# Start-up of the prompt path: x loaded in four column quarters, first weight slot loaded and split earlier, chunk 0 rounded straight from PSUM, PE warm-up matmuls, reordered first input chunks

A Trainium2 kernel in raw Bass, reviewed for correctness before it was run.

## The reference

~~~python
import jax, jax.numpy as jnp
from jax import lax
import numpy as np
D_MODEL = 1024
BATCH = 1
SEQ = 512
DEPTH = 1
DEC_BATCH = 8
DEC_SEQ = 1
PAST_LEN = 1024
PAGE_SIZE = 128
MIX_WIDTH = D_MODEL
MLA_WIDTH = D_MODEL // 2
POOL_WIDTH = MIX_WIDTH - MLA_WIDTH
MLA_HEADS = 4
V_HEAD = MLA_WIDTH // MLA_HEADS
QK_NOPE = 128
QK_ROPE = 64
Q_LORA = 384
KV_LORA = 256
MLA_SCALE = (QK_NOPE + QK_ROPE) ** -0.5
Q_BLOCK = 128
POOL_WINDOWS = (2, 4, 8, 16)
POOL_GROUPS = len(POOL_WINDOWS)
POOL_GROUP_W = POOL_WIDTH // POOL_GROUPS
POOL_STATE = max(POOL_WINDOWS) - 1
N_MEM = 256
MEM_HEADS = 4
MEM_HEAD_DIM = D_MODEL // MEM_HEADS
MEM_SCALE = MEM_HEAD_DIM ** -0.5
D_FF = -(-8 * D_MODEL // (3 * 256)) * 256
IN_WIDTH = Q_LORA + KV_LORA + QK_ROPE + POOL_WIDTH
ROPE_THETA = 10000.0
EPS = 1e-6
kernel_name = "hymba_mla_pool_memxattn_step"
def rmsnorm(x, g):
    xf = x.astype(jnp.float32)
    y = xf * lax.rsqrt(jnp.mean(xf * xf, -1, keepdims=True) + EPS)
    return (y * g.astype(jnp.float32)).astype(x.dtype)
def rope_tables(pos):
    half = QK_ROPE // 2
    inv = jnp.power(ROPE_THETA, -(jnp.arange(half, dtype=jnp.float32) / half))
    ang = pos.astype(jnp.float32)[:, None] * inv[None, :]
    return jnp.cos(ang), jnp.sin(ang)
def apply_rope(x, cos, sin):
    xf = x.astype(jnp.float32)
    x1, x2 = xf[..., : QK_ROPE // 2], xf[..., QK_ROPE // 2:]
    return jnp.concatenate([x1 * cos - x2 * sin, x1 * sin + x2 * cos], -1).astype(x.dtype)
def mixer_inputs(h, pos, w_in, q_norm, w_uq, kv_norm, w_uk):
    B, T = h.shape[:2]
    u = h @ w_in
    i0, i1, i2 = Q_LORA, Q_LORA + KV_LORA, Q_LORA + KV_LORA + QK_ROPE
    cq, ckv, kr, up = u[..., :i0], u[..., i0:i1], u[..., i1:i2], u[..., i2:]
    q = (rmsnorm(cq, q_norm) @ w_uq).reshape(B, T, MLA_HEADS, QK_NOPE + QK_ROPE)
    cos, sin = rope_tables(pos)
    q_rope = apply_rope(q[..., QK_NOPE:], cos[:, None, :], sin[:, None, :])
    q_lat = jnp.einsum('bthn,rhn->bthr', q[..., :QK_NOPE], w_uk)
    c = rmsnorm(ckv, kv_norm)
    k_rope = apply_rope(kr, cos, sin)
    return q_lat, q_rope, c, k_rope, up
def mla_scores(q_lat, q_rope, c, k_rope):
    s = jnp.einsum('bthr,bsr->bhts', q_lat, c).astype(jnp.float32)
    s = s + jnp.einsum('bthp,bsp->bhts', q_rope, k_rope).astype(jnp.float32)
    return s * MLA_SCALE
def mla_attend_prompt(q_lat, q_rope, c, k_rope):
    B, T = q_lat.shape[:2]
    nb = T // Q_BLOCK
    kpos = jnp.arange(T)
    ql = q_lat.reshape(B, nb, Q_BLOCK, MLA_HEADS, KV_LORA).transpose(1, 0, 2, 3, 4)
    qr = q_rope.reshape(B, nb, Q_BLOCK, MLA_HEADS, QK_ROPE).transpose(1, 0, 2, 3, 4)
    qpos = jnp.arange(T).reshape(nb, Q_BLOCK)
    def block(args):
        qlb, qrb, qp = args
        s = mla_scores(qlb, qrb, c, k_rope)
        s = jnp.where(kpos[None, :] <= qp[:, None], s, -jnp.inf)
        p = jax.nn.softmax(s, -1).astype(c.dtype)
        return jnp.einsum('bhts,bsr->bthr', p, c)
    o = lax.map(block, (ql, qr, qpos))
    return o.transpose(1, 0, 2, 3, 4).reshape(B, T, MLA_HEADS, KV_LORA)
def mla_attend_sample(q_lat, q_rope, c_past, kr_past, c_new, kr_new):
    T = q_lat.shape[1]
    P = c_past.shape[1]
    s_past = mla_scores(q_lat, q_rope, c_past, kr_past)
    s_new = mla_scores(q_lat, q_rope, c_new, kr_new)
    s_new = jnp.where(jnp.tril(jnp.ones((T, T), bool)), s_new, -jnp.inf)
    p = jax.nn.softmax(jnp.concatenate([s_past, s_new], -1), -1).astype(c_new.dtype)
    return (jnp.einsum('bhts,bsr->bthr', p[..., :P], c_past)
            + jnp.einsum('bhts,bsr->bthr', p[..., P:], c_new))
def pool_mix(xp, prev, pos0, w_pool, pool_scale):
    B, T, C = xp.shape
    P = prev.shape[1]
    buf = jnp.concatenate([prev, xp], 1)
    cs = jnp.concatenate([jnp.zeros((B, 1, C), jnp.float32),
                          jnp.cumsum(buf.astype(jnp.float32), 1)], 1)
    pos = pos0 + jnp.arange(T)
    hi = cs[:, P + 1:P + 1 + T]
    xf = xp.astype(jnp.float32)
    outs = []
    for g, w in enumerate(POOL_WINDOWS):
        sl = slice(g * POOL_GROUP_W, (g + 1) * POOL_GROUP_W)
        lo = cs[:, P + 1 - w:P + 1 - w + T, sl]
        cnt = jnp.minimum(w, pos + 1).astype(jnp.float32)[None, :, None]
        outs.append((hi[..., sl] - lo) / cnt - xf[..., sl])
    m = jnp.stack(outs, 2).astype(xp.dtype)
    y = jnp.einsum('btgc,gcd->btgd', m, w_pool).reshape(B, T, C) * pool_scale
    return y, buf[:, -POOL_STATE:]
def mixer_out(o_lat, pool_y, w_uv, w_out):
    B, T = o_lat.shape[:2]
    o_mla = jnp.einsum('bthr,rhv->bthv', o_lat, w_uv).reshape(B, T, MLA_WIDTH)
    return jnp.concatenate([o_mla, pool_y], -1) @ w_out
def mem_kv(mem, mem_norm, w_mk, w_mv):
    B = mem.shape[0]
    m = rmsnorm(mem, mem_norm)
    return ((m @ w_mk).reshape(B, N_MEM, MEM_HEADS, MEM_HEAD_DIM),
            (m @ w_mv).reshape(B, N_MEM, MEM_HEADS, MEM_HEAD_DIM))
def mem_attend(h, mk, mv, w_xq, w_xo):
    B, T = h.shape[:2]
    q = (h @ w_xq).reshape(B, T, MEM_HEADS, MEM_HEAD_DIM)
    s = jnp.einsum('bthd,bmhd->bhtm', q, mk).astype(jnp.float32) * MEM_SCALE
    p = jax.nn.softmax(s, -1).astype(mv.dtype)
    o = jnp.einsum('bhtm,bmhd->bthd', p, mv).reshape(B, T, MEM_HEADS * MEM_HEAD_DIM)
    return o @ w_xo
def swiglu(h, w_gate, w_up, w_down):
    return (jax.nn.silu(h @ w_gate) * (h @ w_up)) @ w_down
def setup_inputs(seed: int = 0) -> dict:
    key = jax.random.key(seed)
    ks = iter(jax.random.split(key, 40))
    f32 = jnp.float32
    def nrm(shape, scale=1.0):
        return jax.random.normal(next(ks), shape, f32) * scale
    def gain(shape):
        return 1.0 + 0.05 * nrm(shape)
    n_pages = PAST_LEN // PAGE_SIZE
    n_used = DEC_BATCH * n_pages
    n_phys = n_used + max(1, n_used // 4)
    page_table = jax.random.permutation(next(ks), n_phys)[:n_used].reshape(DEC_BATCH, n_pages).astype(jnp.int32)
    L = DEPTH
    return {
        "x_prompt": nrm((BATCH, SEQ, D_MODEL)),
        "x_sample": nrm((DEC_BATCH, DEC_SEQ, D_MODEL)),
        "mem_prompt": nrm((BATCH, N_MEM, D_MODEL)),
        "cache_kv_latent": nrm((L, n_phys, PAGE_SIZE, KV_LORA)),
        "cache_k_rope": nrm((L, n_phys, PAGE_SIZE, QK_ROPE)),
        "cache_pool": nrm((L, DEC_BATCH, POOL_STATE, POOL_WIDTH)),
        "cache_mem_k": nrm((L, DEC_BATCH, N_MEM, MEM_HEADS, MEM_HEAD_DIM)),
        "cache_mem_v": nrm((L, DEC_BATCH, N_MEM, MEM_HEADS, MEM_HEAD_DIM)),
        "page_table": page_table,
        "norm_mix": gain((L, D_MODEL)),
        "w_in": nrm((L, D_MODEL, IN_WIDTH), D_MODEL ** -0.5),
        "q_norm": gain((L, Q_LORA)),
        "w_uq": nrm((L, Q_LORA, MLA_HEADS * (QK_NOPE + QK_ROPE)), Q_LORA ** -0.5),
        "kv_norm": gain((L, KV_LORA)),
        "w_uk": nrm((L, KV_LORA, MLA_HEADS, QK_NOPE), KV_LORA ** -0.5),
        "w_uv": nrm((L, KV_LORA, MLA_HEADS, V_HEAD), KV_LORA ** -0.5),
        "w_pool": nrm((L, POOL_GROUPS, POOL_GROUP_W, POOL_GROUP_W), POOL_GROUP_W ** -0.5),
        "pool_scale": gain((L, POOL_WIDTH)),
        "w_out": nrm((L, MIX_WIDTH, D_MODEL), MIX_WIDTH ** -0.5),
        "norm_x": gain((L, D_MODEL)),
        "mem_norm": gain((L, D_MODEL)),
        "w_xq": nrm((L, D_MODEL, MEM_HEADS * MEM_HEAD_DIM), D_MODEL ** -0.5),
        "w_mk": nrm((L, D_MODEL, MEM_HEADS * MEM_HEAD_DIM), D_MODEL ** -0.5),
        "w_mv": nrm((L, D_MODEL, MEM_HEADS * MEM_HEAD_DIM), D_MODEL ** -0.5),
        "w_xo": nrm((L, MEM_HEADS * MEM_HEAD_DIM, D_MODEL), D_MODEL ** -0.5),
        "norm_ffn": gain((L, D_MODEL)),
        "w_gate": nrm((L, D_MODEL, D_FF), D_MODEL ** -0.5),
        "w_up": nrm((L, D_MODEL, D_FF), D_MODEL ** -0.5),
        "w_down": nrm((L, D_FF, D_MODEL), D_FF ** -0.5),
        "norm_final": gain((D_MODEL,)),
    }
def reference(x_prompt, x_sample, mem_prompt, cache_kv_latent, cache_k_rope, cache_pool,
              cache_mem_k, cache_mem_v, page_table, norm_mix, w_in, q_norm, w_uq, kv_norm,
              w_uk, w_uv, w_pool, pool_scale, w_out, norm_x, mem_norm, w_xq, w_mk, w_mv,
              w_xo, norm_ffn, w_gate, w_up, w_down, norm_final):
    B, T = x_prompt.shape[:2]
    DB, TS = x_sample.shape[:2]
    past = page_table.shape[1] * PAGE_SIZE
    pos_p = jnp.arange(T)
    pos_s = past + jnp.arange(TS)
    xp, xs = x_prompt, x_sample
    kvl_p, kr_p, pool_p, mk_p, mv_p = [], [], [], [], []
    kvl_s, kr_s, pool_s = [], [], []
    for l in range(DEPTH):
        ql, qr, c, kr, up = mixer_inputs(rmsnorm(xp, norm_mix[l]), pos_p, w_in[l], q_norm[l],
                                         w_uq[l], kv_norm[l], w_uk[l])
        o_lat = mla_attend_prompt(ql, qr, c, kr)
        py, pst = pool_mix(up, jnp.zeros((B, POOL_STATE, POOL_WIDTH), up.dtype), 0,
                           w_pool[l], pool_scale[l])
        xp = xp + mixer_out(o_lat, py, w_uv[l], w_out[l])
        mk, mv = mem_kv(mem_prompt, mem_norm[l], w_mk[l], w_mv[l])
        xp = xp + mem_attend(rmsnorm(xp, norm_x[l]), mk, mv, w_xq[l], w_xo[l])
        xp = xp + swiglu(rmsnorm(xp, norm_ffn[l]), w_gate[l], w_up[l], w_down[l])
        kvl_p.append(c); kr_p.append(kr); pool_p.append(pst); mk_p.append(mk); mv_p.append(mv)
        ql, qr, c_n, kr_n, us = mixer_inputs(rmsnorm(xs, norm_mix[l]), pos_s, w_in[l], q_norm[l],
                                             w_uq[l], kv_norm[l], w_uk[l])
        c_past = cache_kv_latent[l][page_table].reshape(DB, past, KV_LORA)
        kr_past = cache_k_rope[l][page_table].reshape(DB, past, QK_ROPE)
        o_lat = mla_attend_sample(ql, qr, c_past, kr_past, c_n, kr_n)
        sy, sst = pool_mix(us, cache_pool[l], past, w_pool[l], pool_scale[l])
        xs = xs + mixer_out(o_lat, sy, w_uv[l], w_out[l])
        xs = xs + mem_attend(rmsnorm(xs, norm_x[l]), cache_mem_k[l], cache_mem_v[l], w_xq[l], w_xo[l])
        xs = xs + swiglu(rmsnorm(xs, norm_ffn[l]), w_gate[l], w_up[l], w_down[l])
        kvl_s.append(c_n); kr_s.append(kr_n); pool_s.append(sst)
    y_prompt = rmsnorm(xp, norm_final)
    y_sample = rmsnorm(xs, norm_final)
    return (y_prompt, y_sample,
            jnp.stack(kvl_p), jnp.stack(kr_p), jnp.stack(pool_p), jnp.stack(mk_p), jnp.stack(mv_p),
            jnp.stack(kvl_s), jnp.stack(kr_s), jnp.stack(pool_s))
_drawn_inputs = setup_inputs
def setup_inputs(seed=0):
    import zlib
    import numpy as np
    out = dict(_drawn_inputs(seed))
    spreads = {}
    factors = {'cache_k_rope': 3.086, 'q_norm': 8.0, 'norm_x': 8.0}
    for name, (base, spread) in spreads.items():
        noise = np.random.default_rng([zlib.crc32(name.encode()), seed]).standard_normal(out[name].shape)
        drawn = base * np.exp(spread * noise) if base else spread * noise
        out[name] = __import__('jax').numpy.asarray(drawn.astype(out[name].dtype))
    for name, factor in factors.items():
        out[name] = (out[name] * factor).astype(out[name].dtype)
    return out
~~~

## The kernel before

This version passed the check below.

Parts that the change does not touch are left out, as marked.

~~~python
from contextlib import ExitStack
import numpy as np
import concourse.bass as bass
from concourse import mybir
F32 = mybir.dt.float32
F32R = mybir.dt.float32r
I32 = mybir.dt.int32
U32 = mybir.dt.uint32
ALU = mybir.AluOpType
ACT = mybir.ActivationFunctionType
AX = mybir.AxisListType.X
P = 128
D = 1024
KD = D // P
TP = 512
NB = 8
T = TP + NB
TH = T // 2
HALF = [(0, TH), (TH, T)]
PROMPT = [(0, TH), (TH, TP)]
NH = 4
QL, KVL, RP, PW = 384, 256, 64, 512
NOPE = 128
QH = NOPE + RP
KQ = QL // P
PAGE, NPG = 128, 8
NPHYS = 80
TPP = PAGE * NPG // P
NMEM = 256
MD = 256
FF = 2816
NF = FF // P
WINDOWS = (2, 4, 8, 16)
NST = 15
EPS = 1e-6
MLA_SCALE = float(QH) ** -0.5
MEM_SCALE = float(MD) ** -0.5
BIG = -3.0e38
G_MIX, G_X, G_FFN, G_FIN, G_MEM, G_PS, G_Q, G_KV = 0, 8, 16, 24, 32, 40, 44, 47
NG = 49
NC_CONST = 3 * P + 2 * T + 4 * 16 + 1 + NB
SQ = 32
RAW, SPL = 2, 3
RING = 7
IN_TILES = [("ckv", 0), ("ckv", 1), ("krx",), ("up", 3), ("up", 2), ("up", 1), ("up", 0), ("cq", 0), ("cq", 1), ("cq", 2)]
S_IN = 0
S_UK = S_IN + 10
S_POOL = S_UK + 1
S_UQ = S_POOL + 1
S_UV = S_UQ + 3
S_OUT0 = S_UV + 1
NFIRST = 6
OUT_ORDER = [6, 0, 1, 2, 3, 4, 5, 7]
MT_AT = 6
S_UVS = S_OUT0 + NFIRST
S_OUT = S_UVS + 1
S_XQ = S_OUT + KD
MEM_TILES = ([("mm", j) for j in range(4)] + [("mv", 0, i) for i in (0, 1)] + [("mm", 4), ("mm", 5)] +
             [("mv", 1, i) for i in (0, 1)] + [("mm", 6), ("mm", 7)] + [("mv", h, i) for h in (2, 3) for i in (0, 1)])
S_MEM = S_XQ + KD
S_XO = S_MEM + len(MEM_TILES)
S_FFN = S_XO + KD
J0 = 3
NSLOT = S_FFN + 2 * J0
Y_GROUP = [(0, 1, 2), (3,), (4,)]
ROW_START = (0, 128, 256, 264, 392)
WB = 4 * P
NPAIR = 8
PAIR_AT = [6, 7, 0, 1, 2, 3, 4, 5]
NPLAIN = 6
BLOCK_K, LATE_K = ((6, 10), (10, 14)), ((14, 18), (18, 22))
DOWN = [("first", q) for q in range(4)] + [(kind, q) for q in range(3) for kind in ("rows", "block")] + [("block", 3), ("rows", 3)]
U_ROWS = NF + 4
U_LAST = NF + len(DOWN) - 1
FIRST_PIECES, LATE_PIECES = ("C0", "C1", "C2", "C3"), ("B11", "B21", "B12", "B22")
LAST_PIECES = ("R0", "R1", "R2", "R3")
WC = 3 * P
# ... lines 78 to 98 left out
SPREADS = [[[(0, 0), (0, 1)], [(0, 2)]], [[(0, 3), (0, 4)], [(0, 5), (0, 6)]],
# ... lines 100 to 103 left out
QBUF = 4
K_SLOT, V_SLOT = [0, 1, 2, 3, 5, 4, 6, 7], [2, 7, 4, 6, 8, 9, 2, 7]
ADDED = {1: 0, 2: 1, 3: 2, 6: 3}
# ... lines 107 to 305 left out
ROOTS = ["n1", "nkv", "nq", "mem", "nxs", "nx", "nf", "nz0", "nz1", "nz2"]
def in_value(m, f):
    return IN_TILES[m] + (f,)
BY_REST = ("kn", "un", "v")
BY_LOW = ("ot", "py", "pt", "uvs", "mt", "xq", "mv", "cpt", "cpv", "cot")
BY_VALUE = {
# ... lines 312 to 318 left out
def build(nc, a, consts, outs):
    (y_p, y_s, o_kvp, o_krp, o_poolp, o_mk, o_mv, o_kvs, o_krs, o_pools) = outs
    BANK, VAL, SPLIT = Order(bank_order()), Order(val_order()), Order(split_order())
    REST = Order(rest_order())
    ctx = ExitStack()
    with ctx:
        base = -(-nc.sbuf_base // 64) * 64
        RB = T * 4
# ... lines 327 to 346 left out
        is_sample = small[:, 4 * 16 + 1:]
        ones = keep("ones", [P])
        fold = keep("fold", [SQ])
        gT = keep("gT", [64])
# ... lines 351 to 378 left out
        b0 = take(16 * RB)
        B_hi = at("B_hi", [KD, T], F32R, b0)
        B_lo = at("B_lo", [KD, T], F32R, b0 + KD * RB)
        a0 = take(16 * RB)
# ... lines 383 to 401 left out
        PB = 10 * P * 4
        PT_hi = [at(f"PT_hi{i}", [10, P], F32R, o) for i, o in enumerate((o_wuk, o_rstd))]
        PT_lo = [at(f"PT_lo{i}", [10, P], F32R, o_wuk + PB * (i + 1)) for i in range(2)]
        o_ring = take(20480)
        x_nat = at("x_nat", [5, D], F32, o_ring)
        up = at("up", [4, NST + T], F32, o_ring)
        ws1 = at("ws1", [NST + T], F32, o_ring + 8576)
# ... lines 409 to 435 left out
        NK = (KVL + RP) // SQ
# ... lines 437 to 443 left out
        CB, RPB = TPP * KVL * 4, TPP * RP * 4
# ... lines 445 to 452 left out
        S = at("S", [TPP, SQ], F32, o_s)
        own_nat = at("own_nat", [KVL], F32, o_s + 1024)
        PT = at("PT", [TPP, NB, NH], F32, o_s + 2048)
        S_part = [at(f"S_part{i}", [TPP * SQ], F32, o_keys + 1024 * i) for i in range(2)]
        o_rows = at("o_rows", [KVL], F32, o_keys + 2048)
        PS = TPP * SQ + NH
# ... lines 459 to 494 left out
        VW = 2 * NH * NB
# ... lines 496 to 500 left out
        q_rows = nc.dram_tensor("q_rows", [NH, NB, MD], F32, kind="Internal").ap()
# ... lines 502 to 532 left out
        QB = 4 * TH * 4
# ... lines 534 to 539 left out
        D_HI = {"11": b0, "12": b0 + QB, "22": b0 + 2 * QB, "S1": b0 + 3 * QB, "S2": b0 + 4 * QB, "S3": b0 + 5 * QB, "S4": b0 + 6 * QB}
        D_SUM = {"S1": b0 + 7 * QB, "S2": o_S, "S4": o_S + QB}
        D_OF = {}
# ... lines 543 to 557 left out
        ps = ctx.enter_context(nc.psum_tensor("ps", [P, 8, 512], F32))
        accO = ps[:, RING]
        accS = ps[:, RING, KVL:KVL + TPP * SQ]
        def sem(name):
            return ctx.enter_context(nc.semaphore(name))
        bank_full = [sem(f"bank_full{i}") for i in range(RING)]
        bank_free = [sem(f"bank_free{i}") for i in range(RING)]
        w_loaded = [sem(f"w_loaded{i}") for i in range(RAW)]
        w_half = [sem(f"w_half{i}") for i in range(RAW)]
        w_hi, w_lo = sem("w_hi"), sem("w_lo")
        val = sem("val")
        hi, lo = sem("hi"), sem("lo")
        rest_hi, rest_left, rest_lo = sem("rest_hi"), sem("rest_left"), sem("rest_lo")
        root = sem("root")
        sums = sem("sums")
        dve_step, act_step, gp_step = sem("dve_step"), sem("act_step"), sem("gp_step")
        ident_in, xs_in, x_squared, n1_set = sem("ident_in"), sem("xs_in"), sem("x_squared"), sem("n1_set")
        x_in = [sem(f"x_in{i}") for i in (0, 1)]
        mix_in = sem("mix_in")
        consts_in, gains_in, wuk_in, cp_in, rope_in, ids_in, mem_in = (
            sem(n) for n in ("consts_in", "gains_in", "wuk_in", "cp_in", "rope_in", "ids_in", "mem_in"))
        ones_set, pads_set = sem("ones_set"), sem("pads_set")
        pm_made = sem("pm_made")
        old_set = sem("old_set")
        rows_known = sem("rows_known")
        c_in = [sem(f"c_in{b}") for b in range(NB)]
        own_set = sem("own_set")
        fold_set = sem("fold_set")
        part_set = sem("part_set")
        folded = sem("folded")
# ... lines 588 to 628 left out
        PT_ROW = [(0, 4), (4, 7), (8, 10), (7, 8)]
        def pt_parts(i):
            cut = [(0, min(i + 1, 3), slice(i, i + 3 * min(i, 2) + 1, 3))]
            return cut + [(3, 4, slice(7, 8))] if i == 3 else cut
        def gain(row):
            return gT[:, row:row + 1]
        def full(eng, key):
# ... lines 636 to 639 left out
        PIECE = Order(weight_pieces())
        def multiplied(eng, name, j):
            eng.wait_ge(product, PIECE[name, j] + 1)
        own_frees, fills = [0] * RING, [0] * RING
        free_count, fill_count = {}, {}
        for n, key in enumerate(bank_order()):
            if key[0] in ("sx", "sy", "sz", "passed", "d") or key[0] == "e":
                continue
            fills[n % RING] += 1
            fill_count[key] = fills[n % RING]
            if key[0] not in BY_LOW + BY_REST and key[0] not in BY_VALUE and key[0] not in ("sc", "xt"):
                own_frees[n % RING] += 1
                free_count[key] = own_frees[n % RING]
        def copied(eng, c):
            if c % 2:
                eng.wait_ge(hi, SPLIT["x1", c] + 1)
            else:
                eng.wait_ge(val, VAL["x1", c] + 1)
        def freed(eng, key):
            if key[0] == "xt":
                copied(eng, key[1])
            elif key[0] in BY_LOW:
                eng.wait_ge(lo, SPLIT[key] + 1)
            elif key[0] in BY_REST:
                eng.wait_ge(rest_lo, REST[key] + 1)
            elif key[0] in BY_VALUE:
                eng.wait_ge(val, VAL[BY_VALUE[key[0]](*key[1:])] + 1)
            elif key[0] == "sc":
                eng.wait_ge(part_set, key[1] + 1)
# ... lines 669 to 778 left out
        S_OF = {1: (S_hi[:, 0], S_lo[:, 0], S_sum[:, 0]), 2: (S_hi[:, 1], S_lo[:, 1], S_sum[:, 1]),
                3: (S_hi[:, 2], S_lo[:, 2], S_sum[:, 2]),
                4: (B_hi[:, 0:4, TH:T], B_lo[:, 0:4, TH:T], xg[:, 0:4, TH:T])}
        A_OF = {n: (B_hi[:, k0:k0 + 4, c0:c1], B_lo[:, k0:k0 + 4, c0:c1], xg[:, k0:k0 + 4, c0:c1])
                for n, k0, (c0, c1) in ((11, 0, HALF[0]), (12, 4, HALF[0]), (22, 4, HALF[1]))}
# ... lines 784 to 802 left out
        Y_SQUARE = Order([(t, 0) for t in range(5)] + [(t, 1) for t in (0, 1, 3, 4)] + [(t, 2) for t in range(5)])
        Y_CUT = 640
# ... lines 805 to 813 left out
        def _(sp):
            def load_w(s):
                k, n, parts = slots[s]
                view = wraw[:, s % RAW, 0:k * n].rearrange("p (k n) -> p k n", k=k)
                if in_halves(s):
                    (_, _, src), = parts
                    sp.wait_ge(w_lo, 2 * (s - RAW) + 1)
                    sp.dma_start(view[:, 0:k // 2, :], src[:, 0:k // 2, :]).then_inc(w_half[s % RAW], 16)
                    sp.wait_ge(w_lo, 2 * (s - RAW + 1))
                    sp.dma_start(view[:, k // 2:k, :], src[:, k // 2:k, :]).then_inc(w_loaded[s % RAW], 16)
                    return
                if s >= RAW:
                    sp.wait_ge(w_lo, 2 * (s - RAW + 1))
                for c0, width, src in parts:
                    sp.dma_start(view[:, :, c0:c0 + width], src).then_inc(w_loaded[s % RAW], 16)
            sp.dma_start(ident[:, :], consts[:, 0:P]).then_inc(ident_in, 16)
            sp.dma_start(x_nat[0:NB, 4, :], a["x_sample"].rearrange("b t d -> (b t) d")).then_inc(xs_in, 16)
            for i in (0, 1):
                half = slice(i * 512, (i + 1) * 512)
                sp.dma_start(x_nat[:, 0:4, half], a["x_prompt"][0].rearrange("(t p) d -> p t d", p=P)[:, :, half]).then_inc(x_in[i], 16)
                load_w(i)
            c = P
            for t, n in ((perm, P), (mask, P)):
                sp.dma_start(t[:, :], consts[:, c:c + n]).then_inc(consts_in, 16)
                c += n
            sp.dma_start(wuk_raw[:, :, :], a["w_uk"][0].rearrange("(k p) h n -> p k (h n)", p=P)).then_inc(wuk_in, 16)
            sp.dma_start(cp_nat[0:NB * NST, :], a["cache_pool"][0].rearrange("b t c -> (b t) c")).then_inc(cp_in, 16)
            load_w(2)
            load_w(3)
            sp.dma_start(rope_c[:, :], consts[:, c:c + T]).then_inc(rope_in, 16)
            sp.dma_start(rope_s[:, :], consts[:, c + T:c + 2 * T]).then_inc(rope_in, 16)
            sp.dma_start(small[:, :], consts[:, c + 2 * T:]).then_inc(rope_in, 16)
            for i in range(NPG):
                rows = slice(i * P // NPG, (i + 1) * P // NPG)
                sp.dma_start(page_ids[rows, :], a["page_table"][:, i:i + 1].rearrange("b o -> o b")
                             .to_broadcast([P // NPG, NB]), allow_slow_non_contiguous=True).then_inc(ids_in, 16)
            sp.dma_start(o_pools[0, :, 0:NST - 1, :], a["cache_pool"][0, :, 1:NST, :]).then_inc(stored, 16)
            for s in range(4, S_OUT + 3):
                load_w(s)
            sp.wait_ge(lo, SPLIT["uvs",] + 1)
            def load_kv(n):
# ... lines 855 to 857 left out
            for s in range(S_OUT + 3, S_XQ + 2):
                load_w(s)
                if s < S_OUT + 5:
                    t = s - S_OUT - 3
# ... lines 862 to 865 left out
            for b in range(3, 7):
                load_kv(b)
                load_w(S_XQ + b - 1)
            for s in range(S_XQ + 6, S_MEM + 2):
                load_w(s)
            for i in range(2, len(MEM_TILES) + 2):
                load_w(S_MEM + i)
                if i == 3:
                    full(sp, ("xq", KD - 1, 1))
# ... lines 875 to 908 left out
            for s in range(S_XO + 2, NSLOT):
                if s == S_XO + 3:
                    full(sp, ("xo", 0, 0))
                    load_b(J0)
                load_w(s)
            for j in range(J0 + 1, U_LAST + 1):
                if j == U_LAST - 1:
                    multiplied(sp, "C3", U_ROWS - 1)
                    sp.dma_start(g_row[:, :], a["norm_final"].rearrange("(o d) -> o d", o=1).to_broadcast([P, D])).then_inc(g_row_in, 16)
                load_b(j)
            for t in (0, 2, 3):
# ... lines 920 to 928 left out
        def _(gp):
            steps, done = [0], [0]
            def step(ins):
                steps[0] += 1
                ins.then_inc(gp_step, 1)
                gp.wait_ge(gp_step, steps[0])
            gp.memset(ones[:, :], 1.0).then_inc(ones_set, 1)
            gp.wait_ge(ones_set, 1)
            def squares(norm, src, chunks, at_, acc=acc, sq=sq, between=None):
                prev = {"nkv": None, "nq": "nkv", "nx": "nq", "nf": "nx"}[norm]
# ... lines 939 to 976 left out
            for n, g in enumerate((3, 2, 1, 0)):
# ... lines 978 to 985 left out
                x, ws = up[:, g, NST:width], ws1[:, NST:width]
                first, last = slice(0, win - 1), slice(TP, T)
                few, sample = sq[:, 0:win - 1], sq[:, 16:16 + NB]
                if n == 0:
# ... lines 990 to 1044 left out
            def broadcast_rows(g):
                for i, members in enumerate(SPREADS[g]):
# ... lines 1047 to 1052 left out
                    rows = q_rows[h0:h0 + 1, b0_:b1_ + 1, :] if h0 == h1 else q_rows[h0:h1 + 1, b0_:b0_ + 1, :]
                    gp.dma_start(q_by[n % QBUF][:, 0:len(members), :], rows.rearrange("h b d -> (h b) d").unsqueeze(0)
                                 .to_broadcast([P, len(members), MD])).then_inc(q_in[n % QBUF], 16)
            def first_rows():
                broadcast_rows(0)
# ... lines 1058 to 1066 left out
        def _(act):
# ... lines 1068 to 1092 left out
                freed(act, ("qt", h))
                act.dma_start(q_rows[h], q_nat[0:NB, h % 2, :]).then_inc(q_out[h], 16)
            def roots(norm, t):
                after(("ms", norm))
                act.activation(t, t, ACT.Sqrt).then_inc(root, 1)
            row = 0
            for name, n in (("norm_mix", 8), ("norm_x", 8), ("norm_ffn", 8), ("norm_final", 8), ("mem_norm", 8),
                            ("pool_scale", 4), ("q_norm", 3), ("kv_norm", 2)):
                g = a[name] if name == "norm_final" else a[name][0]
                act.dma_start(gains[row:row + n, :], g.rearrange("(c p) -> c p", p=P)).then_inc(gains_in if row else mix_in, 16)
                row += n
            def row_square(t):
                for i in (0, 1):
                    act.wait_ge(x_in[i], 16)
                act.activation(x_sq[:, min(t, 2), :], x_nat[:, t, :], ACT.Square, accum_out=n1[:, t:t + 1]).then_inc(x_squared, 1)
            act.wait_ge(n1_set, 1)
            act.activation(y_first[0:1, :], n1_all[0:1, 6:7], ACT.Sqrt).then_inc(root_ready, 1)
            after(("xsg",))
            high(("xs1",), B_hi[:, :, TP:T], xsg)
            for c in range(KD):
                if c % 2:
                    b = accO if c == 5 else full(act, ("xt", c))
                    if c == 5:
                        act.wait_ge(xt5_full, 1)
                    act.activation(xT[:, c, 0:TP], b, ACT.Copy)
                    high(("x1", c), B_hi[:, c, 0:TP], b, gain(G_MIX + c))
                else:
                    after(("x1", c))
                    high(("x1", c), B_hi[:, c, 0:TP], xT[:, c, 0:TP], gain(G_MIX + c))
                if c == 0:
                    split_w(0)
                if c == 3:
                    split_w(1)
                    row_square(0)
                if c == 5:
                    row_square(1)
            row_square(3)
            act.wait_ge(xs_in, 16)
            act.activation(x_sq[0:NB, 3, :], x_nat[0:NB, 4, :], ACT.Square, accum_out=n1[0:NB, 4:5]).then_inc(x_squared, 1)
            after(("ms", "n1"))
            act.activation(n1, n1, ACT.Sqrt).then_inc(root, 1)
            def turned_weights():
                for h in range(NH):
                    frees(act.activation(wukT[:, h, :], full(act, ("wuk", h))[:, 0:KVL], ACT.Copy), ("wuk", h))
                act.wait_ge(consts_in, 32)
                act.activation(copies[:, :, :, :], ident[:, :].rearrange("p (k x) -> p k x", x=SQ).unsqueeze(2)
                               .to_broadcast([P, P // SQ, P // SQ, SQ]), ACT.Copy).then_inc(copies_made, 1)
                act.activation(ident_r[:, :], ident[:, :], ACT.Copy).then_inc(mask_made, 1)
                act.activation(mask_r[:, :], mask[:, :], ACT.Copy, scale=1e-8).then_inc(mask_made, 1)
                act.activation(minus_r[:, :], ident[:, :], ACT.Copy, scale=-1.0).then_inc(mask_made, 1)
            def gained(m):
                for f, (c0, c1) in enumerate(HALF):
                    after(("cq", m, f))
                    high(("cq", m, f), cqg_hi[:, m, c0:c1], cq[:, m, c0:c1], gain(G_Q + m))
            def pooled(g):
                act.wait_ge(pm_made, 4 - g)
# ... lines 1149 to 1174 left out
            def pool_out(g, f):
                c0, c1 = HALF[f]
                high(("py", g, f), A_hi[:, 4 + g, c0:c1], full(act, ("py", g, f))[:, 0:TH], gain(G_PS + g))
            def rotary_raw(p):
                for f, (c0, c1) in enumerate(HALF):
# ... lines 1180 to 1271 left out
            def attended(h):
                act.wait_ge(pv_done, h + 1)
                high(("pv", h), A_hi[:, h, 0:TP], accO)
            value_high(0)
            query_low(3, 1)
# ... lines 1277 to 1285 left out
            for i in range(P // SQ):
                group = slice(SQ * i, SQ * (i + 1))
                ins = act.activation(q_diag_by[group, :, i, :], x[group, 0:NK * NB * NH].rearrange("p (x h) -> p x h", h=NH), ACT.Copy)
                if i < P // SQ - 1:
# ... lines 1290 to 1331 left out
            for n, m in enumerate(OUT_ORDER):
# ... lines 1333 to 1337 left out
                for f, (c0, c1) in enumerate(HALF):
                    after(("xo1", m, f))
                    high(("xo1", m, f), B_hi[:, m, c0:c1], xT[:, m, c0:c1], gain(G_X + m))
                if n == MT_AT - 3:
                    roots("mem", mem_ss[:, 2:4])
                if n == MT_AT:
                    for k in range(4):
                        b = full(act, ("mt", k))
                        act.activation(mT_hi[:, 2 * k, :], b[:, 0:NMEM], ACT.Copy, scale=gain(G_MEM + 2 * k))
                        high(("mt", k), mT_hi[:, 2 * k + 1, :], b[:, NMEM:2 * NMEM], gain(G_MEM + 2 * k + 1))
            for m in range(KD):
                split_w(S_XQ + m + 2)
# ... lines 1350 to 1456 left out
            act.wait_ge(v_used, NB)
            act.activation(co_nat[:, :], accO[:, 0:MD], ACT.Copy).then_inc(co_set, 1)
            high(("cot",), by_chunk(A_hi), by_row(full(act, ("cot",))))
            mixed(3)
# ... lines 1461 to 1470 left out
            for m in range(KD):
                split_w(S_XO + m + 2)
                if m == 3:
                    act.activation(srow[0:1, 15:16], ones[0:1, 0:1], ACT.Sqrt).then_inc(root_ready, 1)
                if m == 4:
                    piece_high("B11", J0)
# ... lines 1477 to 1494 left out
            for j in range(J0):
# ... lines 1496 to 1500 left out
                if j == 0:
                    b = full(act, ("bf",))
                    act.activation(rstd[:, TP:T], accO[:, 0:NB], ACT.Copy)
                    stage(("bf",), rstd[:, 0:TP], b)
                if j == 1:
# ... lines 1506 to 1576 left out
            piece_high("C3", NF)
            act.activation(y_first[0:1, :], ones[0:1, 0:1], ACT.Sqrt).then_inc(root_ready, 1)
            def operand_high(name):
                after(("DS", int(name[1])) if name[0] == "S" else ("h", BLOCK_K[1][1] - 1))
# ... lines 1581 to 1661 left out
            act.wait_ge(last_rows, 1)
            row_squares(3, 2, accO[:, 0:2 * P])
            rooted(1)
            scaled_row(x_row[1], 1, 0)
# ... lines 1666 to 1672 left out
        def _(dve):
# ... lines 1674 to 1717 left out
            dve.wait_ge(ident_in, 16)
            dve.tensor_reduce(fold[:, :], ident[:, :].rearrange("p (g x) -> p x g", x=SQ), AX, ALU.add).then_inc(fold_set, 1)
            value(("gT",), dve.tensor_copy(gT[:, 0:KD], full(dve, ("gain",))[:, 0:KD]))
            b = full(dve, ("xs",))[:, 0:KD * NB].rearrange("p (c n) -> p c n", c=KD)
            own(("gT",))
            value(("xsg",), dve.tensor_tensor(xsg, b, gT[:, G_MIX:G_MIX + KD].unsqueeze(2).to_broadcast([P, KD, NB]), ALU.mult))
            value(("xs1",), dve.tensor_copy(xT[:, :, TP:T], b))
            low(("xs1",), B_lo[:, :, TP:T], xsg, B_hi[:, :, TP:T])
            def copy_x(c):
                value(("x1", c), dve.tensor_copy(xT[:, c, 0:TP], full(dve, ("xt", c))))
            def low_x(c):
                low(("x1", c), B_lo[:, c, 0:TP], xT[:, c, 0:TP], B_hi[:, c, 0:TP], gain(G_MIX + c))
            copy_x(0)
            low_x(0)
            split_w(0)
            copy_x(2)
            low_x(1)
            low_x(2)
            low_x(3)
            split_w(1)
            copy_x(4)
            low_x(4)
            low_x(5)
            copy_x(6)
            low_x(6)
            low_x(7)
            dve.wait_ge(n1_set, 1)
            for i in (0, 1):
                dve.wait_ge(x_in[i], 16)
            dve.tensor_tensor_reduce(x_sq2[:, :], x_nat[:, 2, :], x_nat[:, 2, :], 1.0, 0.0, ALU.mult, ALU.add,
                                     n1[:, 2:3]).then_inc(x_squared, 1)
            dve.wait_ge(x_squared, 5)
            value(("ms", "n1"), dve.tensor_scalar(n1, n1, 1.0 / D, EPS, ALU.mult, ALU.add))
            dve.wait_ge(root, ROOTS.index("n1") + 1)
            step(dve.reciprocal(n1, n1))
            for t in range(4):
                dve.tensor_scalar(n1_diag[:, t, :], ident[:, :], n1[:, t:t + 1], None, ALU.mult)
            value(("n1d",), dve.tensor_scalar(n1_diag_s[0:NB, :], ident[0:NB, 0:NB], n1[0:NB, 4:5], None, ALU.mult))
            def rope(x, dst, rot_key, f, out_key):
                c0, c1 = HALF[f]
# ... lines 1758 to 1779 left out
            def gained(m):
                for f, (c0, c1) in enumerate(HALF):
                    low(("cq", m, f), cqg_lo[:, m, c0:c1], cq[:, m, c0:c1], cqg_hi[:, m, c0:c1], gain(G_Q + m))
            def pooled(g):
                low(("pm", g), pm_lo[g], pm[(3 - g) % 2][:, :], pm_hi[g], 1.0 / WINDOWS[g])
            for m in range(10):
                split_w(S_IN + m + 2)
                if m == 0:
                    b = full(dve, ("bc",))
                    dve.tensor_copy(rstd[:, 0:TP], b)
                    value(("bc",), dve.tensor_copy(rstd[:, TP:T], accO[:, 0:NB]))
                    evicted(0)
                if m:
# ... lines 1793 to 1817 left out
                if m == 6:
                    b = full(dve, ("bk",))
                    settle()
                    for r in (0, 1):
                        value(("c", r, 1), dve.scalar_tensor_tensor(cT[:, r, TP:T], cT[:, r, TP:T], gain(G_KV + r), accO[:, 0:NB],
                                                                    ALU.mult, ALU.mult))
                    for r in (0, 1):
                        value(("c", r, 0), dve.scalar_tensor_tensor(cT[:, r, 0:TP], cT[:, r, 0:TP], gain(G_KV + r), b,
                                                                    ALU.mult, ALU.mult))
                    for r in (0, 1):
# ... lines 1828 to 1838 left out
            for g in (3, 2, 1, 0):
                for f, (c0, c1) in enumerate(HALF):
                    low(("py", g, f), A_lo[:, 4 + g, c0:c1], full(dve, ("py", g, f))[:, 0:TH], A_hi[:, 4 + g, c0:c1],
                        gain(G_PS + g))
            value(("ms", "nq"), dve.tensor_scalar(rq[:, :], full(dve, ("ssq", "nq"))[:, 0:4 + NB], 1.0 / QL, EPS, ALU.mult, ALU.add))
            split_w(S_UQ + 2)
# ... lines 1845 to 1860 left out
            dve.wait_ge(qs_raw, NH)
            value(("qs",), dve.tensor_tensor(qs[:, :, :], qs[:, :, :], rq[:, 4:4 + NB].unsqueeze(1).to_broadcast([P, NH, NB]), ALU.mult))
            us = units()
            def maxes(n):
# ... lines 1865 to 1878 left out
            def over_heads(x):
                return x.unsqueeze(2).to_broadcast([P, NB, NH])
            dve.tensor_tensor(cols[:, 0], qls[:, 0], over_heads(cT[:, 0, TP:T]), ALU.mult)
            dve.tensor_tensor(cols[:, 1], qls[:, 1], over_heads(cT[:, 1, TP:T]), ALU.mult)
# ... lines 1883 to 1895 left out
            def attended(h):
                dve.wait_ge(pv_done, h + 1)
                low(("pv", h), A_lo[:, h, 0:TP], accO, A_hi[:, h, 0:TP])
            def turn_pages(j0, j1):
                dve.transpose(turned_c[:, 0, j0:j1].rearrange("p j k t -> p (j k t)"),
                              past_c[0][:, j0:j1].rearrange("p j r -> p (j r)"))
            def turn_first(part):
                if part == 0:
                    dve.wait_ge(c_in[0], 32)
                    turn_pages(0, 3)
                elif part == 1:
                    turn_pages(3, 6)
                else:
# ... lines 1909 to 1933 left out
            attended(NH - 1)
            groups = [slice(SQ * i, SQ * (i + 1)) for i in range(P // SQ)]
            def gather_rows(column):
                for i, g in enumerate(groups):
# ... lines 1938 to 2430 left out
            def gained_pair(key, dst, t, c):
                b = full(dve, key)
                dve.wait_ge(y_sq, Y_SQUARE[t + 1, c // 256 - 1] + 1)
                value(key, dve.tensor_tensor(dst[:, 0:2, c:c + 2 * P], b[:, :].rearrange("p (t n) -> p t n", t=2),
                                             g_row[:, c:c + 2 * P].unsqueeze(1).to_broadcast([P, 2, 2 * P]), ALU.mult))
            def last_added(m):
                multiplied(dve, "R3", U_LAST)
# ... lines 2438 to 2473 left out
            dve.wait_ge(last_rows, 1)
            last_gained(3, accO)
            inverse(1)
            scaled_row(3)
# ... lines 2478 to 2482 left out
        def _(pe):
# ... lines 2484 to 2502 left out
            def mm3(dst, left, right, first, last):
                pe.matmul(dst, left[0], right[0], start=first, stop=False)
                pe.matmul(dst, left[0], right[1], start=False, stop=False)
                return pe.matmul(dst, left[1], right[0], start=False, stop=last)
            def tile(key, s, rights, c0=0, n=TH, last_low=None):
                b = out(key)
                for k, right in enumerate(rights):
                    if last_low and k == len(rights) - 1:
                        split(last_low)
                    ins = mm3(b[:, 0:n], w(s, k, c0), right, k == 0, k == len(rights) - 1)
                filled(ins, key)
                return ins
            pe.wait_ge(ident_in, 16)
            b_gain, b_xs = out(("gain",)), out(("xs",))
            xt = [out(("xt", c)) for c in range(5)] + [accO]
            def turn_x(t, c):
                return pe.transpose(xt[c][:, t * P:(t + 1) * P], x_nat[:, t, c * P:(c + 1) * P], ident[:, :])
            pe.wait_ge(mix_in, 16)
            filled(pe.transpose(b_gain[:, 0:KD], gains[0:KD, :], ident[0:KD, 0:KD]), ("gain",))
            pe.wait_ge(xs_in, 16)
            for c in range(KD):
                ins = pe.transpose(b_xs[:, c * NB:(c + 1) * NB], x_nat[0:NB, 4, c * P:(c + 1) * P], ident[0:NB, 0:NB])
            filled(ins, ("xs",))
            def turn_into(c):
                for t in range(4):
                    ins = turn_x(t, c)
                return ins
            pe.wait_ge(x_in[0], 16)
            for c in range(4):
                filled(turn_into(c), ("xt", c))
            def turn_chunk(c):
                xt.append(out(("xt", c)))
                filled(turn_into(c), ("xt", c))
            def in_chunk(m, k):
                split(("x1", k))
                for f, (c0, c1) in enumerate(HALF):
                    ins = mm3(in_bank[m][f][:, 0:TH], w(S_IN + m, k), (B_hi[:, k, c0:c1], B_lo[:, k, c0:c1]), k == 0, k == KD - 1)
                    if k == KD - 1:
                        filled(ins, ("in", m, f))
            in_bank = [[out(("in", 0, f)) for f in (0, 1)]]
            split(("xs1",))
            weights(S_IN)
            in_chunk(0, 0)
            pe.wait_ge(x_in[1], 16)
            filled(turn_into(4), ("xt", 4))
            turn_into(5).then_inc(xt5_full, 1)
            in_chunk(0, 1)
            turn_chunk(6)
            turn_chunk(7)
            b_bc = out(("bc",))
            in_bank.append([out(("in", 1, f)) for f in (0, 1)])
            in_chunk(0, 2)
            in_chunk(0, 3)
            weights(S_IN + 1)
            for k in range(KD):
                in_chunk(1, k)
                if k < 4:
                    in_chunk(0, k + 4)
            pe.wait_ge(ones_set, 1)
            after(("n1d",))
            pe.wait_ge(hi, SPLIT["x1", 5] + 1)
            for t in range(4):
                pe.matmul(b_bc[:, t * P:(t + 1) * P], ones[:, :], n1_diag[:, t, :], start=True, stop=True)
            filled(pe.matmul(accO[:, 0:NB], ones[0:NB, :], n1_diag_s[0:NB, :], start=True, stop=True), ("bc",))
            pe.wait_ge(consts_in, 32)
            for f in (0, 1):
                passed(("passed", f))
            for m in range(2, 10):
                weights(S_IN + m)
                for f, (c0, c1) in enumerate(HALF):
                    ins = tile(("in", m, f), S_IN + m, [(B_hi[:, k, c0:c1], B_lo[:, k, c0:c1]) for k in range(KD)])
                if m == 2:
                    pe.wait_ge(gains_in, 16 * 7)
# ... lines 2576 to 2592 left out
                if m == 4:
                    b = out(("ssq", "nkv"))
                    pe.wait_ge(sums, 2)
                    for t in range(4):
                        pe.matmul(b[:, t:t + 1], acc[:, t * P:(t + 1) * P], ones[:, 0:1], start=True, stop=True)
                    filled(pe.matmul(b[0:NB, 4:5], acc[:, TP:T], ones[:, 0:1], start=True, stop=True), ("ssq", "nkv"))
                if m == 6:
                    b = out(("bk",))
                    after(("nkd",))
                    for t in range(4):
                        pe.matmul(b[:, t * P:(t + 1) * P], ones[:, :], n1_diag[:, t, :], start=True, stop=True)
                    filled(pe.matmul(accO[:, 0:NB], ones[0:NB, :], n1_diag_s[0:NB, :], start=True, stop=True), ("bk",))
                if m == 8:
                    after(("c", 1, 0))
# ... lines 2607 to 2662 left out
            for t in range(4):
                pe.matmul(b[:, t:t + 1], acc[:, t * P:(t + 1) * P], ones[:, 0:1], start=True, stop=True)
            filled(pe.matmul(b[:, 4:4 + NB], ones[:, :], acc[:, TP:T], start=True, stop=True), ("ssq", "nq"))
            latent = [[(cqg_hi[:, k, c0:c1], cqg_lo[:, k, c0:c1]) for k in range(KQ)] for c0, c1 in HALF]
            weights(S_UQ)
# ... lines 2668 to 2694 left out
            def scores(h, i):
                if i == 0:
                    pe.wait_ge(rest_lo, REST["un", h, 1] + 1)
                    split(("qr", h // 2, 1))
                q, n = slice(i * P, (i + 1) * P), (i + 1) * P
                b = out(("s", h, i))
                mm3(b[:, 0:n], (A_hi[:, h, q], A_lo[:, h, q]), (kn_hi[:, h, 0:n], kn_lo[:, h, 0:n]), True, False)
# ... lines 2702 to 2752 left out
            def values(h):
# ... lines 2754 to 2760 left out
                rows = [(p_hi[:, k0:k1, :], p_lo[:, k0:k1, :]) for k0, k1 in PT_ROW]
                pe.matmul(accO, v[0][0], rows[0][0], start=True, stop=False)
                for j in (1, 2, 3):
                    mm3(accO[:, j * P:TP], v[j], rows[j], False, False)
                pe.matmul(accO, v[0][0], rows[0][1], start=False, stop=False)
                pe.matmul(accO, v[0][1], rows[0][0], start=False, stop=True).then_inc(pv_done, 1)
            after(("sprod",))
            filled(pe.matmul(out(("snew",))[0:SQ, 0:1], cols[:, 0].rearrange("p b h -> p (b h)"), ones[:, 0:1],
                             start=True, stop=True), ("snew",))
            def first_out(chunks):
# ... lines 2771 to 2819 left out
            A = lambda c0, c1: [(A_hi[:, k, c0:c1], A_lo[:, k, c0:c1]) for k in range(KD)]
# ... lines 2821 to 2863 left out
            B = lambda c0, c1: [(B_hi[:, k, c0:c1], B_lo[:, k, c0:c1]) for k in range(KD)]
# ... lines 2865 to 3210 left out
            turn_rows(("z", 2), 2, range(4, KD))
            last_row(accO, 3, (2, 3)).then_inc(last_rows, 1)
            b = out(("z", 4))
            filled(last_row(b, 4, (0, 1, 2, 3)), ("z", 4))
            assert uses[0] == len(BANK.at)
_INS = ["x_prompt", "x_sample", "mem_prompt", "cache_kv_latent", "cache_k_rope", "cache_pool", "cache_mem_k",
# ... lines 3217 to 3219 left out
_OUTS = [(1, TP, D), (NB, 1, D), (1, 1, TP, KVL), (1, 1, TP, RP), (1, 1, NST, PW), (1, 1, NMEM, NH, MD),
# ... lines 3221 to 3241 left out
def kernel(**inputs):
# ... lines 3243 to 3246 left out
    for name in _INS:
        x = np.ascontiguousarray(inputs[name])
        arrays[f"in_{name}_dram"] = x
        aps[name] = nc.dram_tensor(f"in_{name}_dram", x.shape, mybir.dt.from_np(x.dtype), kind="ExternalInput").ap()
    table = constants()
    arrays["in_consts_dram"] = table
    consts = nc.dram_tensor("in_consts_dram", table.shape, F32, kind="ExternalInput").ap()
    outs = [nc.dram_tensor(f"out_{i}_dram", shape, F32, kind="ExternalOutput").ap() for i, shape in enumerate(_OUTS)]
# ... lines 3255 to 3258 left out
~~~

## The change

The change shortens the kernel's opening. The prompt activations arrive in four 256-column DMAs, each with its own semaphore, so that transposes start on the first quarter while the rest is in flight, and weight slot 0 is loaded and split ahead of them. ScalarE forms the high part of chunk 0 directly from the transposed bank instead of waiting for VectorE's copy. A few matmuls on `ones` keep TensorE busy early, and the row squares move behind the chunk loop.

~~~diff
--- before.py
+++ after.py
@@ -571,9 +571,9 @@
         root = sem("root")
         sums = sem("sums")
         dve_step, act_step, gp_step = sem("dve_step"), sem("act_step"), sem("gp_step")
         ident_in, xs_in, x_squared, n1_set = sem("ident_in"), sem("xs_in"), sem("x_squared"), sem("n1_set")
-        x_in = [sem(f"x_in{i}") for i in (0, 1)]
+        x_in = [sem(f"x_in{i}") for i in range(4)]
         mix_in = sem("mix_in")
         consts_in, gains_in, wuk_in, cp_in, rope_in, ids_in, mem_in = (
             sem(n) for n in ("consts_in", "gains_in", "wuk_in", "cp_in", "rope_in", "ids_in", "mem_in"))
         ones_set, pads_set = sem("ones_set"), sem("pads_set")
@@ -650,11 +650,11 @@
             if key[0] not in BY_LOW + BY_REST and key[0] not in BY_VALUE and key[0] not in ("sc", "xt"):
                 own_frees[n % RING] += 1
                 free_count[key] = own_frees[n % RING]
         def copied(eng, c):
-            if c % 2:
+            if c % 2 or c == 0:
                 eng.wait_ge(hi, SPLIT["x1", c] + 1)
-            else:
+            if c % 2 == 0:
                 eng.wait_ge(val, VAL["x1", c] + 1)
         def freed(eng, key):
             if key[0] == "xt":
                 copied(eng, key[1])
@@ -827,12 +827,13 @@
                 for c0, width, src in parts:
                     sp.dma_start(view[:, :, c0:c0 + width], src).then_inc(w_loaded[s % RAW], 16)
             sp.dma_start(ident[:, :], consts[:, 0:P]).then_inc(ident_in, 16)
             sp.dma_start(x_nat[0:NB, 4, :], a["x_sample"].rearrange("b t d -> (b t) d")).then_inc(xs_in, 16)
-            for i in (0, 1):
-                half = slice(i * 512, (i + 1) * 512)
-                sp.dma_start(x_nat[:, 0:4, half], a["x_prompt"][0].rearrange("(t p) d -> p t d", p=P)[:, :, half]).then_inc(x_in[i], 16)
-                load_w(i)
+            load_w(0)
+            for i in range(4):
+                part = slice(i * 256, (i + 1) * 256)
+                sp.dma_start(x_nat[:, 0:4, part], a["x_prompt"][0].rearrange("(t p) d -> p t d", p=P)[:, :, part]).then_inc(x_in[i], 16)
+            load_w(1)
             c = P
             for t, n in ((perm, P), (mask, P)):
                 sp.dma_start(t[:, :], consts[:, c:c + n]).then_inc(consts_in, 16)
                 c += n
@@ -1101,32 +1102,32 @@
                 g = a[name] if name == "norm_final" else a[name][0]
                 act.dma_start(gains[row:row + n, :], g.rearrange("(c p) -> c p", p=P)).then_inc(gains_in if row else mix_in, 16)
                 row += n
             def row_square(t):
-                for i in (0, 1):
+                for i in range(4):
                     act.wait_ge(x_in[i], 16)
                 act.activation(x_sq[:, min(t, 2), :], x_nat[:, t, :], ACT.Square, accum_out=n1[:, t:t + 1]).then_inc(x_squared, 1)
             act.wait_ge(n1_set, 1)
             act.activation(y_first[0:1, :], n1_all[0:1, 6:7], ACT.Sqrt).then_inc(root_ready, 1)
             after(("xsg",))
             high(("xs1",), B_hi[:, :, TP:T], xsg)
+            split_w(0)
             for c in range(KD):
-                if c % 2:
+                if c == 0:
+                    high(("x1", c), B_hi[:, c, 0:TP], full(act, ("xt", c)), gain(G_MIX + c))
+                elif c % 2:
                     b = accO if c == 5 else full(act, ("xt", c))
                     if c == 5:
                         act.wait_ge(xt5_full, 1)
                     act.activation(xT[:, c, 0:TP], b, ACT.Copy)
                     high(("x1", c), B_hi[:, c, 0:TP], b, gain(G_MIX + c))
                 else:
                     after(("x1", c))
                     high(("x1", c), B_hi[:, c, 0:TP], xT[:, c, 0:TP], gain(G_MIX + c))
-                if c == 0:
-                    split_w(0)
-                if c == 3:
+                if c == 5:
                     split_w(1)
-                    row_square(0)
-                if c == 5:
-                    row_square(1)
+            row_square(0)
+            row_square(1)
             row_square(3)
             act.wait_ge(xs_in, 16)
             act.activation(x_sq[0:NB, 3, :], x_nat[0:NB, 4, :], ACT.Square, accum_out=n1[0:NB, 4:5]).then_inc(x_squared, 1)
             after(("ms", "n1"))
@@ -1726,24 +1727,24 @@
             def copy_x(c):
                 value(("x1", c), dve.tensor_copy(xT[:, c, 0:TP], full(dve, ("xt", c))))
             def low_x(c):
                 low(("x1", c), B_lo[:, c, 0:TP], xT[:, c, 0:TP], B_hi[:, c, 0:TP], gain(G_MIX + c))
+            split_w(0)
             copy_x(0)
             low_x(0)
-            split_w(0)
             copy_x(2)
             low_x(1)
             low_x(2)
             low_x(3)
-            split_w(1)
             copy_x(4)
             low_x(4)
             low_x(5)
+            split_w(1)
             copy_x(6)
             low_x(6)
             low_x(7)
             dve.wait_ge(n1_set, 1)
-            for i in (0, 1):
+            for i in range(4):
                 dve.wait_ge(x_in[i], 16)
             dve.tensor_tensor_reduce(x_sq2[:, :], x_nat[:, 2, :], x_nat[:, 2, :], 1.0, 0.0, ALU.mult, ALU.add,
                                      n1[:, 2:3]).then_inc(x_squared, 1)
             dve.wait_ge(x_squared, 5)
@@ -2511,8 +2512,13 @@
                         split(last_low)
                     ins = mm3(b[:, 0:n], w(s, k, c0), right, k == 0, k == len(rights) - 1)
                 filled(ins, key)
                 return ins
+            def run_up(n):
+                for _ in range(n):
+                    pe.matmul(accO, ones[:, :], ones[:, :].unsqueeze(1).to_broadcast([P, 4, P]), start=True, stop=True)
+            pe.wait_ge(ones_set, 1)
+            run_up(1)
             pe.wait_ge(ident_in, 16)
             b_gain, b_xs = out(("gain",)), out(("xs",))
             xt = [out(("xt", c)) for c in range(5)] + [accO]
             def turn_x(t, c):
@@ -2526,11 +2532,13 @@
             def turn_into(c):
                 for t in range(4):
                     ins = turn_x(t, c)
                 return ins
-            pe.wait_ge(x_in[0], 16)
-            for c in range(4):
-                filled(turn_into(c), ("xt", c))
+            run_up(2)
+            for i in (0, 1):
+                pe.wait_ge(x_in[i], 16)
+                for c in (2 * i, 2 * i + 1):
+                    filled(turn_into(c), ("xt", c))
             def turn_chunk(c):
                 xt.append(out(("xt", c)))
                 filled(turn_into(c), ("xt", c))
             def in_chunk(m, k):
@@ -2542,24 +2550,24 @@
             in_bank = [[out(("in", 0, f)) for f in (0, 1)]]
             split(("xs1",))
             weights(S_IN)
             in_chunk(0, 0)
-            pe.wait_ge(x_in[1], 16)
+            in_chunk(0, 1)
+            pe.wait_ge(x_in[2], 16)
             filled(turn_into(4), ("xt", 4))
             turn_into(5).then_inc(xt5_full, 1)
-            in_chunk(0, 1)
+            in_chunk(0, 2)
+            in_chunk(0, 3)
+            pe.wait_ge(x_in[3], 16)
             turn_chunk(6)
             turn_chunk(7)
             b_bc = out(("bc",))
             in_bank.append([out(("in", 1, f)) for f in (0, 1)])
-            in_chunk(0, 2)
-            in_chunk(0, 3)
+            for k in range(4, KD):
+                in_chunk(0, k)
             weights(S_IN + 1)
             for k in range(KD):
                 in_chunk(1, k)
-                if k < 4:
-                    in_chunk(0, k + 4)
-            pe.wait_ge(ones_set, 1)
             after(("n1d",))
             pe.wait_ge(hi, SPLIT["x1", 5] + 1)
             for t in range(4):
                 pe.matmul(b_bc[:, t * P:(t + 1) * P], ones[:, :], n1_diag[:, t, :], start=True, stop=True)
~~~

## The check

The check is the build for the chip, then a run in the instruction-level simulator with its race detector on. The run must end, and the outputs must be finite and agree with the reference within bounds. The ways it can end:

A. it passes
B. a data race: two accesses to the same memory (SBUF, PSUM or DRAM) that nothing orders, a PSUM bank conflict among them
C. a semaphore race: a wait that different increments can meet, or an increment or clear that is not ordered with a wait and can change what the wait sees
D. deadlock or hang: instructions wait on each other for ever, whether the build finds the cycle, the simulator stops, or the run times out
E. NaN or inf turns up in an output or on the way
F. wrong values: finite, but they differ from the reference by more than the check allows
G. a read of memory that was never written or still holds another tile's data, or an access out of bounds
H. the build refuses the kernel: no space, an operand or instruction that the hardware rules do not allow, or a check of the builder such as low-precision accumulation
I. the chip stops the program with an error

## The review, before the run

**x_nat and x_in.** Part `i` holds columns 256i to 256i+255, which are chunks 2i and 2i+1. PE waits `x_in[0]` for chunks 0 and 1, `x_in[1]` for 2 and 3, `x_in[2]` for 4 and 5, and `x_in[3]` for 6 and 7. Both square paths wait for all four. Each semaphore gets a single 16. Safe.

**Weights.** `load_w(0)` and `load_w(1)` take no wait since s < RAW. `load_w(2)` and `load_w(3)` still wait for `w_lo` 2 and 4. ACT and DVE still split slot 0 before slot 1. Safe.

**Ring.** The order of `out` calls is unchanged: gain 0, xs 1, xt0–xt4 in banks 2–6, in(0) in 0 and 1, xt6 in 2, xt7 in 3, bc in 4, in(1) in 5 and 6. xt6 reuses xt0's bank, which now has two readers. `copied` waits on both `hi` and `val` for c == 0, so the overwrite is ordered.

**Deadlock.** PE's chunks 0 and 1 need the low parts of x1 0 and 1, which need only xt0–xt2, filled before. Chunks 2 and 3 need xt2 and xt3. xt4 and xt5 are filled before anything needs x1 4 or 5. `split_w(1)` sits after chunk 5 on both engines. No cycle found.

**accO.** `run_up` writes bank 7 before `turn_into(5)`, on the same in-order engine, and nobody reads its result. A 512-column, three-dimensional moving operand already appears in `values`. `ones_set` is waited for first, so dropping the later wait is sound. The `hi` wait for x1 5 still guards the `bc` write.

**x_squared.** Four increments come from ACT and one from DVE, against a wait for 5. The squares use distinct `x_sq` slots. Safe.

**xT chunk 0, the least trusted place.** DVE runs `copy_x(0)`, which writes `xT[:, 0, 0:TP]`, and then `low_x(0)`, which reads it. In the old code ACT did `after(("x1", 0))` before `high`. The chain was therefore DVE copy → `val` → ACT → `hi` → DVE low, and the `hi` wait also proved that DVE's own copy had finished.

Now ACT does `high(("x1", c), B_hi[:, c, 0:TP], full(act, ("xt", c)), gain(G_MIX + c))` with no wait on `val`. The `hi` wait says nothing about the copy any more. If `hi` is already up, `low_x(0)` follows the copy with no semaphore between them. `split_w(0)` now stands before both, so it does not separate them either.

The Trainium skill's VectorE page says that the drain does not make a same-engine read-after-write safe. The kernel agrees: `own(("gT",))`, `settle()` and `step(dve.reciprocal(n1, n1))` exist for exactly this purpose. The body of `low` is not shown. Its other visible callers are covered through ACT or PE, so it probably waits on `hi` alone. Odd chunks remain safe because ACT writes both `xT` and the high part; chunks 2, 4 and 6 keep `after`.

**Bank 2, same cause.** ACT's `high` and DVE's `copy_x(0)` both start on xt0's full signal and read the same bank and quadrants, with no order between them. The Trainium skill's PSUM page counts read against read by two engines as a collision. Elsewhere the kernel orders such pairs: `low(("py", …))` follows `hi`, and `gained_pair` waits on `y_sq` before reading the bank. Whether the detector reports read against read is less certain than the missing wait on `xT`.

**Numerics.** ACT rounds the same fp32 value as before, and `run_up` leaves finite numbers that are overwritten. In the simulator's order the values should be right, so the race report would come first.

Chances: A 0.19, B 0.71, C 0.02, D 0.03, E 0.01, F 0.01, G 0.01, H 0.02, I 0.00.

Forecast: B

## The result

The version failed with a data race.

~~~text
PsumBankConflict: PSUM bank conflict (core 0): DVE READ(ps) and the earlier Activation READ(ps) both use PSUM bank 2, partitions 0-31, and nothing orders them: the earlier instruction is Activation instruction #13 and engine DVE is only synchronized with Activation instructions through #12. Two engines may not access one 2048-byte PSUM bank within the same 32-partition quadrant at the same time, reads included and whether or not their bytes overlap (here partitions 0-127 on Activation and 0-127 on DVE): the bank is one single-ported RAM per partition and the hardware does not arbitrate. On trn2 the NEFF runs to completion and NRT reports TRAINIUM_NC_ERROR_TYPE_PSUM_COLLISION (NRT_EXEC_COMPLETED_WITH_ERR, code 1004), a colliding read can return corrupted data and a colliding Activation or DVE write is mostly dropped; measured for every pairing of a PE write, an Activation read or write and a DVE read or write in one block, clean across quadrants and across banks. Order the two with a semaphore wait, or put them on different banks. (neuron-cc's scheduler fences such pairs, in a pass concourse does not run; Tile serializes the accesses to each PSUM bank.)
Prior Instruction I-1119 : ACT Activation wait:S[bank_full2]>=1 out=[dt.float32r@B_hi_83_set:[[4160, 128], [1, 512]]] in=[dt.float32@ps_set+1024:[[4096, 128], [1, 512]], 0, dt.float32@gT_59_set:[[64, 128], [1, 1]], 0] func=ActivationFunctionType.Copy  update:S[hi]++1
Current Instruction I-3035 : DVE TensorCopy wait:S[bank_full2]>=1 out=[dt.float32@xT_49_set:[[4160, 128], [1, 512]]] in=[dt.float32@ps_set+1024:[[4096, 128], [1, 512]]]  update:S[val]++1
~~~

## The repair

A later version passed the same check. Against the failing version:

~~~diff
--- before.py
+++ after.py
@@ -645,21 +645,21 @@
         for n, key in enumerate(bank_order()):
             if key[0] in ("sx", "sy", "sz", "passed", "d") or key[0] == "e":
                 continue
             fills[n % RING] += 1
             fill_count[key] = fills[n % RING]
             if key[0] not in BY_LOW + BY_REST and key[0] not in BY_VALUE and key[0] not in ("sc", "xt"):
                 own_frees[n % RING] += 1
                 free_count[key] = own_frees[n % RING]
         def copied(eng, c):
-            if c % 2 or c == 0:
+            if c % 2:
                 eng.wait_ge(hi, SPLIT["x1", c] + 1)
-            if c % 2 == 0:
+            else:
                 eng.wait_ge(val, VAL["x1", c] + 1)
         def freed(eng, key):
             if key[0] == "xt":
                 copied(eng, key[1])
             elif key[0] in BY_LOW:
                 eng.wait_ge(lo, SPLIT[key] + 1)
             elif key[0] in BY_REST:
                 eng.wait_ge(rest_lo, REST[key] + 1)
             elif key[0] in BY_VALUE:
@@ -1723,20 +1723,20 @@
             own(("gT",))
             value(("xsg",), dve.tensor_tensor(xsg, b, gT[:, G_MIX:G_MIX + KD].unsqueeze(2).to_broadcast([P, KD, NB]), ALU.mult))
             value(("xs1",), dve.tensor_copy(xT[:, :, TP:T], b))
             low(("xs1",), B_lo[:, :, TP:T], xsg, B_hi[:, :, TP:T])
             def copy_x(c):
                 value(("x1", c), dve.tensor_copy(xT[:, c, 0:TP], full(dve, ("xt", c))))
             def low_x(c):
                 low(("x1", c), B_lo[:, c, 0:TP], xT[:, c, 0:TP], B_hi[:, c, 0:TP], gain(G_MIX + c))
             split_w(0)
+            low(("x1", 0), B_lo[:, 0, 0:TP], full(dve, ("xt", 0)), B_hi[:, 0, 0:TP], gain(G_MIX))
             copy_x(0)
-            low_x(0)
             copy_x(2)
             low_x(1)
             low_x(2)
             low_x(3)
             copy_x(4)
             low_x(4)
             low_x(5)
             split_w(1)
             copy_x(6)
~~~

## Which parts matter

Each of these was run through the same check:

- only the part of the repair at lines 654 to 656 (from `if c % 2 or c == 0:`) of the failing version: failed with a data race, as before
- only the part of the repair at lines 1732 to 1733 (from `copy_x(0)`) of the failing version: passed the check

## Why

The fault is a pair of unordered reads of one PSUM bank. In the chunk loop, ScalarE's branch for `c == 0` became `high(("x1", c), B_hi[:, c, 0:TP], full(act, ("xt", c)), gain(G_MIX + c))`, which reads the transposed bank itself. VectorE kept `copy_x(0)`, that is `tensor_copy(xT[:, c, 0:TP], full(dve, ("xt", c)))`, which reads the same bank.

`out` is called for gain, xs and then xt chunk 0, so that chunk takes ring bank 2. The message agrees: both inputs are at `ps_set+1024`, and 1024 fp32 elements are two banks of 512. Both instructions carry only `wait:S[bank_full2]>=1`. TensorE's one increment releases both, and neither waits for the other.

The message says VectorE is synchronized with Activation only through #12, and the conflicting read is #13. Both read 128 partitions, so every quadrant is shared.

Before the change, chunk 0 took the general even branch: `after(("x1", c))`, then a read of `xT`. ScalarE did not touch the bank, and it waited for VectorE's copy. The change removed that wait and added the second reader in one step. `split_w(0)` precedes both reads, but on this path it did not let VectorE know of #13.

The effective part of the repair is on VectorE. `low(("x1", 0), B_lo[:, 0, 0:TP], full(dve, ("xt", 0)), B_hi[:, 0, 0:TP], gain(G_MIX))` now stands before `copy_x(0)`, and `low_x(0)` is gone. `low` consumes `B_hi`, which #13 writes with `update:S[hi]++1`, so it has to wait for `hi`. Its body is not printed; the passing run supports that it waits before it reads the bank. That wait puts VectorE past #13, and `copy_x(0)` follows on the same engine. Run alone, this part passed. It is a cure, because the two engines really take turns on the bank.

The other part returns `copied` to a single wait per chunk. Run alone, it failed with the same kind of race. In the printed lines `copied` is called from `freed`, which governs when a bank may be overwritten for a later use, so there it does not order two readers of the present one. The failing version's double wait was correct. After the repair, VectorE's copy comes after its own wait on `hi`, so waiting on `val` covers ScalarE's read too, and the whole repair passed with it. It saves a wait and cures nothing.

The four `x_in` quarters, the order of `load_w`, `run_up`, the moved row squares and the reordered `in_chunk` calls are untouched by the repair, so none of them caused the failure.

The evidence does not settle whether a second hazard lay behind the first. In the failing version `low_x(0)` read `xT` directly after `copy_x(0)` wrote it, and the `hi` wait no longer proved the copy complete. `copy_x(0)` comes first on VectorE and the report names it, so no printed report covers that read. The repair removes the question, because `low` takes its input from the bank. A bare `dve.wait_ge(hi, SPLIT["x1", 0] + 1)` before `copy_x(0)` would order the bank, but would leave that read as it was (not run).

## On a chip

Yes, it could do harm: the Trainium skill's PSUM page reports that a ScalarE read overlapping a VectorE read in one bank and quadrant raised PSUM_COLLISION (status 1004) on every execute measured, with colliding readers mostly getting wrong data. Here that could corrupt `B_hi`, `xT` or both for chunk 0. Whether the two reads overlap in a given run depends on timing, because one semaphore releases both but each engine reaches its read after its own earlier work; no chip run is shown.

## The review in hindsight

The forecast was right, and the paragraph "Bank 2, same cause" names the reported pair exactly: `high` and `copy_x(0)` "both start on xt0's full signal and read the same bank and quadrants, with no order between them". What decided it was comparing the old `after(("x1", 0))` with the new branch and asking what now orders ScalarE and VectorE.

The real flaw is the ranking. The review called `xT` chunk 0 the least trusted place and wrote "Whether the detector reports read against read is less certain than the missing wait on `xT`." The `xT` suspicion rested on the body of `low`, which is left out, while both reads of the bank stood in printed calls (the bodies of `full` and `high` are left out too). The review's own evidence, that `low(("py", …))` follows `hi` and `gained_pair` waits on `y_sq`, points to the kernel ordering readers of one bank in two other places. VectorE's program order also puts `copy_x(0)` before `low_x(0)`, so a detector that counts pairs of reads would meet the bank pair first.

The ring, `x_in`, `accO` and deadlock checks held up: the repair left those lines alone, apart from dropping one wait in `copied`.

## What to carry to other kernels

When a change lets a second engine read a PSUM bank directly, list every reader of that bank and find the wait that orders each pair; two unordered reads on different engines count as a conflict when they share a 32-partition quadrant of the bank. A common "bank full" semaphore orders each reader after the writer, not the readers among themselves. A free condition that waits for both readers protects only the next overwrite. When a wait is removed because its data now comes from elsewhere, check what else that wait was ordering.
